# Spatial-gating stage: each unit's u and z projections run as one interleaved matmul stream over two alternating pairs of PSUM banks

A Trainium2 kernel in raw Bass, reviewed for correctness before it was run.

## The reference

~~~python
import math
import jax, jax.numpy as jnp
from jax import lax
import numpy as np
D_MODEL = 1024
BATCH = 1
SEQ = 512
DEPTH = 2
EPS = 1e-6
DA_HEADS = 8
DA_QK_DIM = 64
DA_V_DIM = 2 * DA_QK_DIM
DA_WIDTH = DA_HEADS * DA_V_DIM
Q_BLOCK = 128
ML_HEADS = 4
ML_QK_DIM = 128
ML_V_DIM = 256
ML_WIDTH = ML_HEADS * ML_V_DIM
ML_CHUNK = 128
CONV_WIDTH = 4
SG_GROUPS = 8
SG_CHUNK = 128
SG_WIDTH = 2 * D_MODEL
SG_GROUP_DIM = SG_WIDTH // SG_GROUPS
EVEN_SIZES = (
    DA_HEADS * 2 * DA_QK_DIM,
    DA_HEADS * 2 * DA_QK_DIM,
    DA_WIDTH,
    DA_WIDTH,
    2 * ML_HEADS * ML_QK_DIM,
    ML_WIDTH,
    ML_HEADS,
    ML_HEADS,
    ML_WIDTH,
    ML_WIDTH,
)
EVEN_IN = sum(EVEN_SIZES)
ODD_SIZES = (SG_WIDTH, SG_WIDTH, SG_WIDTH)
ODD_IN = sum(ODD_SIZES)
def _split(t, sizes):
    out, off = [], 0
    for n in sizes:
        out.append(t[..., off:off + n])
        off += n
    return out
def rmsnorm(x, g):
    xf = x.astype(jnp.float32)
    y = xf * lax.rsqrt(jnp.mean(xf * xf, axis=-1, keepdims=True) + EPS)
    return (y * g.astype(jnp.float32)).astype(x.dtype)
def causal_dwconv(x, w, b):
    S = x.shape[1]
    xp = jnp.pad(x, ((0, 0), (CONV_WIDTH - 1, 0), (0, 0)))
    return sum(w[j] * xp[:, j:j + S] for j in range(CONV_WIDTH)) + b
def diff_attention(q, k, v, lam):
    B, S = q.shape[:2]
    nb = S // Q_BLOCK
    qb = (q * DA_QK_DIM ** -0.5).reshape(B, nb, Q_BLOCK, DA_HEADS, 2, DA_QK_DIM)
    qb = qb.transpose(1, 0, 3, 4, 2, 5)
    kt = k.transpose(0, 2, 3, 1, 4)
    vt = v.transpose(0, 2, 1, 3)
    k_pos = jnp.arange(S)
    def block(args):
        qi, i = args
        s = jnp.einsum('bhcqd,bhckd->bhcqk', qi, kt).astype(jnp.float32)
        q_pos = i * Q_BLOCK + jnp.arange(Q_BLOCK)
        s = jnp.where(k_pos[None, :] <= q_pos[:, None], s, -jnp.inf)
        p = jax.nn.softmax(s, axis=-1)
        a = p[:, :, 0] - lam * p[:, :, 1]
        return jnp.einsum('bhqk,bhkv->bhqv', a.astype(vt.dtype), vt)
    o = lax.map(block, (qb, jnp.arange(nb)))
    return o.transpose(1, 0, 3, 2, 4).reshape(B, S, DA_HEADS, DA_V_DIM)
def mlstm_chunkwise(q, k, v, i_pre, f_pre):
    B, S, H, dk = q.shape
    dv = v.shape[-1]
    L = ML_CHUNK
    nc = S // L
    f32 = jnp.float32
    def chunks(t):
        t = t.astype(f32).reshape(B, nc, L, H, *t.shape[3:])
        return jnp.moveaxis(t, 3, 1)
    qc = chunks(q) * dk ** -0.5
    kc = chunks(k)
    vc = chunks(v)
    ic = chunks(i_pre)
    lf = jax.nn.log_sigmoid(chunks(f_pre))
    bcum = jnp.cumsum(lf, axis=-1)
    b_last = bcum[..., -1]
    g = b_last[..., None] - bcum + ic
    def step(carry, inp):
        C, n, m = carry
        bl, gs, ks, vs = inp
        m_new = jnp.maximum(bl + m, jnp.max(gs, axis=-1))
        decay = jnp.exp(bl + m - m_new)
        w = jnp.exp(gs - m_new[..., None])
        C_new = decay[..., None, None] * C + jnp.einsum('bhl,bhlk,bhlv->bhkv', w, ks, vs)
        n_new = decay[..., None] * n + jnp.einsum('bhl,bhlk->bhk', w, ks)
        return (C_new, n_new, m_new), (C, n, m)
    init = (jnp.zeros((B, H, dk, dv), f32), jnp.zeros((B, H, dk), f32), jnp.zeros((B, H), f32))
    xs = (jnp.moveaxis(b_last, 2, 0), jnp.moveaxis(g, 2, 0),
          jnp.moveaxis(kc, 2, 0), jnp.moveaxis(vc, 2, 0))
    _, (C_prev, n_prev, m_prev) = lax.scan(step, init, xs)
    C_prev = jnp.moveaxis(C_prev, 0, 2)
    n_prev = jnp.moveaxis(n_prev, 0, 2)
    m_prev = jnp.moveaxis(m_prev, 0, 2)
    causal = jnp.tril(jnp.ones((L, L), dtype=bool))
    log_d = bcum[..., :, None] - bcum[..., None, :] + ic[..., None, :]
    log_d = jnp.where(causal, log_d, -jnp.inf)
    log_inter = bcum + m_prev[..., None]
    m_t = jnp.maximum(log_inter, jnp.max(log_d, axis=-1))
    dmat = jnp.exp(log_d - m_t[..., None])
    inter_w = jnp.exp(log_inter - m_t)
    qk = jnp.einsum('bhctd,bhcsd->bhcts', qc, kc) * dmat
    num = (jnp.einsum('bhcts,bhcsv->bhctv', qk, vc)
           + inter_w[..., None] * jnp.einsum('bhctd,bhcdv->bhctv', qc, C_prev))
    den = jnp.sum(qk, axis=-1) + inter_w * jnp.einsum('bhctd,bhcd->bhct', qc, n_prev)
    h = num / jnp.maximum(jnp.abs(den), jnp.exp(-m_t))[..., None]
    h = jnp.moveaxis(h, 1, 3).reshape(B, S, H, dv)
    return h.astype(q.dtype)
def even_mixer(h, layer, w_in, b_igate, b_fgate, conv_w, conv_b,
               lambda_q1, lambda_k1, lambda_q2, lambda_k2, da_head_g, ml_head_g, w_out):
    B, S, _ = h.shape
    p = jnp.einsum('bsd,de->bse', h, w_in)
    da_q, da_k, da_v, da_z, ml_qk, ml_v, ml_i, ml_f, ml_o, ml_z = _split(p, EVEN_SIZES)
    f32 = jnp.float32
    lam_init = 0.8 - 0.6 * math.exp(-0.3 * layer)
    lam = (jnp.exp(jnp.dot(lambda_q1.astype(f32), lambda_k1.astype(f32)))
           - jnp.exp(jnp.dot(lambda_q2.astype(f32), lambda_k2.astype(f32))) + lam_init)
    o_a = diff_attention(da_q.reshape(B, S, DA_HEADS, 2, DA_QK_DIM),
                         da_k.reshape(B, S, DA_HEADS, 2, DA_QK_DIM),
                         da_v.reshape(B, S, DA_HEADS, DA_V_DIM), lam)
    o_a = rmsnorm(o_a, da_head_g) * (1.0 - lam_init)
    y_a = o_a.reshape(B, S, DA_WIDTH) * jax.nn.silu(da_z)
    qk = jax.nn.silu(causal_dwconv(ml_qk, conv_w, conv_b))
    ml_q, ml_k = _split(qk, (ML_HEADS * ML_QK_DIM, ML_HEADS * ML_QK_DIM))
    hm = mlstm_chunkwise(ml_q.reshape(B, S, ML_HEADS, ML_QK_DIM),
                         ml_k.reshape(B, S, ML_HEADS, ML_QK_DIM),
                         ml_v.reshape(B, S, ML_HEADS, ML_V_DIM),
                         ml_i + b_igate, ml_f + b_fgate)
    hm = hm * jax.nn.sigmoid(ml_o).reshape(B, S, ML_HEADS, ML_V_DIM)
    hm = rmsnorm(hm, ml_head_g)
    y_b = hm.reshape(B, S, ML_WIDTH) * jax.nn.silu(ml_z)
    y = jnp.concatenate([y_a, y_b], axis=-1)
    return jnp.einsum('bse,ed->bsd', y, w_out)
def odd_mixer(h, sg_norm_g, w_in, w_spatial, b_spatial, w_out):
    B, S, _ = h.shape
    nc = S // SG_CHUNK
    p = jnp.einsum('bsd,de->bse', h, w_in)
    u, v, z = _split(p, ODD_SIZES)
    u = jax.nn.gelu(u)
    v = rmsnorm(jax.nn.gelu(v), sg_norm_g)
    vg = v.reshape(B, nc, SG_CHUNK, SG_GROUPS, SG_GROUP_DIM)
    causal = jnp.tril(jnp.ones((SG_CHUNK, SG_CHUNK), dtype=w_spatial.dtype))
    wm = w_spatial * causal
    vs = jnp.einsum('gts,bcsgd->bctgd', wm, vg) + b_spatial.T[None, None, :, :, None]
    y = u * vs.reshape(B, S, SG_WIDTH) * jax.nn.silu(z)
    return jnp.einsum('bse,ed->bsd', y, w_out)
def first_inputs(seed: int = 0) -> dict:
    key = jax.random.key(seed)
    ks = jax.random.split(key, 24)
    f32 = jnp.float32
    def nrm(k, shape, scale):
        return jax.random.normal(k, shape, f32) * scale
    def gain(k, n):
        return 1.0 + 0.05 * jax.random.normal(k, (n,), f32)
    return {
        "x": nrm(ks[0], (BATCH, SEQ, D_MODEL), 1.0),
        "l0_pre_g": gain(ks[1], D_MODEL),
        "l0_w_in": nrm(ks[2], (D_MODEL, EVEN_IN), D_MODEL ** -0.5),
        "l0_b_igate": nrm(ks[3], (ML_HEADS,), 0.1),
        "l0_b_fgate": 3.0 + nrm(ks[4], (ML_HEADS,), 0.5),
        "l0_conv_w": nrm(ks[5], (CONV_WIDTH, 2 * ML_HEADS * ML_QK_DIM), CONV_WIDTH ** -0.5),
        "l0_conv_b": nrm(ks[6], (2 * ML_HEADS * ML_QK_DIM,), 0.02),
        "l0_lambda_q1": nrm(ks[7], (DA_QK_DIM,), 0.1),
        "l0_lambda_k1": nrm(ks[8], (DA_QK_DIM,), 0.1),
        "l0_lambda_q2": nrm(ks[9], (DA_QK_DIM,), 0.1),
        "l0_lambda_k2": nrm(ks[10], (DA_QK_DIM,), 0.1),
        "l0_da_head_g": gain(ks[11], DA_V_DIM),
        "l0_ml_head_g": gain(ks[12], ML_V_DIM),
        "l0_w_out": nrm(ks[13], (DA_WIDTH + ML_WIDTH, D_MODEL), (DA_WIDTH + ML_WIDTH) ** -0.5),
        "l0_post_g": gain(ks[14], D_MODEL),
        "l1_pre_g": gain(ks[15], D_MODEL),
        "l1_w_in": nrm(ks[16], (D_MODEL, ODD_IN), D_MODEL ** -0.5),
        "l1_sg_norm_g": gain(ks[17], SG_WIDTH),
        "l1_w_spatial": nrm(ks[18], (SG_GROUPS, SG_CHUNK, SG_CHUNK), SG_CHUNK ** -0.5),
        "l1_b_spatial": 1.0 + nrm(ks[19], (SG_GROUPS, SG_CHUNK), 0.1),
        "l1_w_out": nrm(ks[20], (SG_WIDTH, D_MODEL), SG_WIDTH ** -0.5),
        "l1_post_g": gain(ks[21], D_MODEL),
    }
def first_block(x, l0_pre_g, l0_w_in, l0_b_igate, l0_b_fgate, l0_conv_w, l0_conv_b,
              l0_lambda_q1, l0_lambda_k1, l0_lambda_q2, l0_lambda_k2, l0_da_head_g,
              l0_ml_head_g, l0_w_out, l0_post_g,
              l1_pre_g, l1_w_in, l1_sg_norm_g, l1_w_spatial, l1_b_spatial, l1_w_out, l1_post_g):
    layers = [
        (l0_pre_g, l0_post_g, (l0_w_in, l0_b_igate, l0_b_fgate, l0_conv_w, l0_conv_b,
                               l0_lambda_q1, l0_lambda_k1, l0_lambda_q2, l0_lambda_k2,
                               l0_da_head_g, l0_ml_head_g, l0_w_out)),
        (l1_pre_g, l1_post_g, (l1_sg_norm_g, l1_w_in, l1_w_spatial, l1_b_spatial, l1_w_out)),
    ]
    h = x
    for l in range(DEPTH):
        pre_g, post_g, params = layers[l]
        hn = rmsnorm(h, pre_g)
        if l % 2 == 0:
            y = even_mixer(hn, l, *params)
        else:
            y = odd_mixer(hn, *params)
        h = h + rmsnorm(y, post_g)
    return h
DEPTH_2 = 1
N_META = 16
CONV_WIDTH_2 = 3
D_CONV = D_MODEL
CONV_GROUPS = 16
SB_HEAD_DIM = 64
SB_HEADS = 16
D_ATTN = SB_HEADS * SB_HEAD_DIM
N_BRANCH = 2
D_IN = 3 * D_CONV + 3 * D_ATTN + N_BRANCH * D_MODEL
D_FF = 2816
RMS_EPS = 1e-6
def rms_norm(x, g):
    xf = x.astype(jnp.float32)
    y = xf * lax.rsqrt(jnp.mean(xf * xf, axis=-1, keepdims=True) + RMS_EPS)
    return (y * g.astype(jnp.float32)).astype(x.dtype)
def causal_dwconv_2(x, w):
    k, c = w.shape
    return lax.conv_general_dilated(
        x, w.reshape(k, 1, c).astype(x.dtype),
        window_strides=(1,), padding=[(k - 1, 0)],
        dimension_numbers=("NWC", "WIO", "NWC"),
        feature_group_count=c)
def stick_breaking_attention(q, k, v):
    seq_len = q.shape[1]
    scale = 1.0 / math.sqrt(q.shape[-1])
    bounds = [(0, N_META)] + [(s, min(s + Q_BLOCK, seq_len))
                              for s in range(N_META, seq_len, Q_BLOCK)]
    outs = []
    for q0, q1 in bounds:
        qb = q[:, q0:q1]
        kb = k[:, :q1]
        vb = v[:, :q1].astype(jnp.float32)
        z = jnp.einsum("bqhd,bkhd->bhqk", qb, kb,
                       preferred_element_type=jnp.float32) * scale
        t_idx = jnp.arange(q0, q1)[:, None]
        s_idx = jnp.arange(q1)[None, :]
        causal = s_idx < t_idx
        log_beta = jax.nn.log_sigmoid(z)
        log_fail = jnp.where(causal, log_beta - z, 0.0)
        survive = lax.cumsum(log_fail, axis=3, reverse=True) - log_fail
        a = jnp.where(causal, jnp.exp(log_beta + survive), 0.0)
        o = jnp.einsum("bhqk,bkhd->bqhd", a, vb)
        outs.append(o.astype(v.dtype))
    return jnp.concatenate(outs, axis=1)
def hybrid_mixer(xn, w_in, conv_w_mix, w_proj_conv, w_proj_attn, b_gate, w_out):
    bsz, seq_len, _ = xn.shape
    h = xn @ w_in
    splits = np.cumsum([D_CONV, D_CONV, D_CONV, D_ATTN, D_ATTN, D_ATTN, D_MODEL])
    b_c, c_c, h_c, q, k, v, g_conv, g_attn = jnp.split(h, list(splits), axis=-1)
    y_conv = b_c * causal_dwconv_2(c_c * h_c, conv_w_mix)
    branch_conv = y_conv @ w_proj_conv
    hd = (bsz, seq_len, SB_HEADS, SB_HEAD_DIM)
    o = stick_breaking_attention(q.reshape(hd), k.reshape(hd), v.reshape(hd))
    branch_attn = o.reshape(bsz, seq_len, D_ATTN) @ w_proj_attn
    gate_conv = jax.nn.sigmoid(g_conv + b_gate[0])
    gate_attn = jax.nn.sigmoid(g_attn + b_gate[1])
    merged = gate_conv * branch_conv + gate_attn * branch_attn
    return merged @ w_out
def conv_gated_mlp(xn, w_up_gate, conv_w_ffn, w_down):
    u, g = jnp.split(xn @ w_up_gate, 2, axis=-1)
    u = causal_dwconv_2(u, conv_w_ffn)
    return (jax.nn.gelu(u) * g) @ w_down
def second_inputs(seed: int = 0) -> dict:
    key = jax.random.key(seed)
    ks = jax.random.split(key, 16)
    f32 = jnp.float32
    def normal(k, shape, scale):
        return jax.random.normal(k, shape, f32) * scale
    def gain(k):
        return 1.0 + normal(k, (DEPTH_2, D_MODEL), 0.05)
    return {
        "x": normal(ks[0], (BATCH, SEQ, D_MODEL), 1.0),
        "meta_tokens": normal(ks[1], (N_META, D_MODEL), 1.0),
        "g_pre_mix": gain(ks[2]),
        "w_in": normal(ks[3], (DEPTH_2, D_MODEL, D_IN), D_MODEL ** -0.5),
        "conv_w_mix": normal(ks[4], (DEPTH_2, CONV_WIDTH_2, D_CONV), CONV_WIDTH_2 ** -0.5),
        "w_proj_conv": normal(ks[5], (DEPTH_2, D_CONV, D_MODEL), D_CONV ** -0.5),
        "w_proj_attn": normal(ks[6], (DEPTH_2, D_ATTN, D_MODEL), D_ATTN ** -0.5),
        "b_gate": normal(ks[7], (DEPTH_2, N_BRANCH, D_MODEL), 0.02),
        "w_out": normal(ks[8], (DEPTH_2, D_MODEL, D_MODEL), D_MODEL ** -0.5),
        "g_post_mix": gain(ks[9]),
        "g_pre_ffn": gain(ks[10]),
        "w_up_gate": normal(ks[11], (DEPTH_2, D_MODEL, 2 * D_FF), D_MODEL ** -0.5),
        "conv_w_ffn": normal(ks[12], (DEPTH_2, CONV_WIDTH_2, D_FF), CONV_WIDTH_2 ** -0.5),
        "w_down": normal(ks[13], (DEPTH_2, D_FF, D_MODEL), D_FF ** -0.5),
        "g_post_ffn": gain(ks[14]),
    }
def second_block(x, meta_tokens, g_pre_mix, w_in, conv_w_mix, w_proj_conv, w_proj_attn,
              b_gate, w_out, g_post_mix, g_pre_ffn, w_up_gate, conv_w_ffn, w_down,
              g_post_ffn):
    bsz = x.shape[0]
    meta = jnp.broadcast_to(meta_tokens[None].astype(x.dtype), (bsz, N_META, D_MODEL))
    h = jnp.concatenate([meta, x], axis=1)
    for layer in range(DEPTH_2):
        mix = hybrid_mixer(rms_norm(h, g_pre_mix[layer]), w_in[layer], conv_w_mix[layer],
                           w_proj_conv[layer], w_proj_attn[layer], b_gate[layer],
                           w_out[layer])
        h = h + rms_norm(mix, g_post_mix[layer])
        ffn = conv_gated_mlp(rms_norm(h, g_pre_ffn[layer]), w_up_gate[layer],
                             conv_w_ffn[layer], w_down[layer])
        h = h + rms_norm(ffn, g_post_ffn[layer])
    return h[:, N_META:, :]
def setup_inputs(seed=0):
    out = dict(first_inputs(seed))
    for name, value in second_inputs(seed + 1).items():
        if name != "x":
            out[name + "_2"] = value
    return out
def reference(
    x, l0_pre_g, l0_w_in, l0_b_igate, l0_b_fgate, l0_conv_w, l0_conv_b, l0_lambda_q1,
    l0_lambda_k1, l0_lambda_q2, l0_lambda_k2, l0_da_head_g, l0_ml_head_g, l0_w_out, l0_post_g,
    l1_pre_g, l1_w_in, l1_sg_norm_g, l1_w_spatial, l1_b_spatial, l1_w_out, l1_post_g,
    meta_tokens_2, g_pre_mix_2, w_in_2, conv_w_mix_2, w_proj_conv_2, w_proj_attn_2, b_gate_2,
    w_out_2, g_post_mix_2, g_pre_ffn_2, w_up_gate_2, conv_w_ffn_2, w_down_2, g_post_ffn_2,
):
    x = first_block(
        x, l0_pre_g, l0_w_in, l0_b_igate, l0_b_fgate, l0_conv_w, l0_conv_b, l0_lambda_q1,
        l0_lambda_k1, l0_lambda_q2, l0_lambda_k2, l0_da_head_g, l0_ml_head_g, l0_w_out,
        l0_post_g, l1_pre_g, l1_w_in, l1_sg_norm_g, l1_w_spatial, l1_b_spatial, l1_w_out,
        l1_post_g,
    )
    return second_block(
        x, meta_tokens_2, g_pre_mix_2, w_in_2, conv_w_mix_2, w_proj_conv_2, w_proj_attn_2,
        b_gate_2, w_out_2, g_post_mix_2, g_pre_ffn_2, w_up_gate_2, conv_w_ffn_2, w_down_2,
        g_post_ffn_2,
    )
_drawn_inputs = setup_inputs
def setup_inputs(seed=0):
    import zlib
    import numpy as np
    out = dict(_drawn_inputs(seed))
    spreads = {}
    factors = {'l0_b_igate': 64.0,
     'l0_conv_b': 3.16,
     'l0_lambda_q2': 5.565,
     'l0_lambda_k2': 27.493,
     'b_gate_2': 8.0,
     'l0_lambda_q1': 64.0,
     'l0_lambda_k1': 64.0}
    for name, (base, spread) in spreads.items():
        noise = np.random.default_rng([zlib.crc32(name.encode()), seed]).standard_normal(out[name].shape)
        drawn = base * np.exp(spread * noise) if base else spread * noise
        out[name] = __import__('jax').numpy.asarray(drawn.astype(out[name].dtype))
    for name, factor in factors.items():
        out[name] = (out[name] * factor).astype(out[name].dtype)
    return out
~~~

## The kernel before

This version passed the check below.

Parts that the change does not touch are left out, as marked.

~~~python
import math
from contextlib import ExitStack
import concourse.bass as bass
from concourse import mybir
ALU = mybir.AluOpType
ACT = mybir.ActivationFunctionType
F32 = mybir.dt.float32
F32R = mybir.dt.float32r
BF16 = mybir.dt.bfloat16
AX_X = mybir.AxisListType.X
P = 128
EPS = 1e-6
MASKED = -1e30
LAM_INIT = 0.8 - 0.6 * math.exp(-0.3 * 0)
NSLOT = 4
AHEAD = 3
def weight_slot(const, it, per):
    assert per % NSLOT == 0
    return (const + NSLOT - 1) % NSLOT, const // NSLOT + (per // NSLOT) * it
def need(eng, sem, n):
    if not (isinstance(n, int) and n <= 0):
        eng.wait_ge(sem, n)
# ... lines 23 to 41 left out
):
    _, T, D = x.shape
    KD = D // P
    NT = T // P
    NM = meta_tokens_2.shape[0]
    TF = NM + T
    MA = 4
    A0 = NM - MA
    TA = TF - A0
    QD = l0_lambda_q1.shape[0]
    HD = D // (2 * QD)
    HM = l0_b_igate.shape[0]
    KW = l0_conv_w.shape[0]
    KF = w_down_2.shape[1] // P
    HS = D // QD
    KW2 = conv_w_mix_2.shape[1]
    NP = KD
    SG = l1_w_spatial.shape[0]
    GROWS = 32 + HM
# ... lines 61 to 73 left out
    ROWS = [
# ... lines 75 to 94 left out
    N_FIRST_LOADS, N_ROW_LOADS = len(ROWS[0]) + 4 + 2, len(ROWS[1]) + len(ROWS[2])
    with ExitStack() as ctx:
        def sem(name):
            return ctx.enter_context(nc.semaphore(name))
# ... lines 99 to 152 left out
        X = region(2 * KD * TF * 4)
        x_hi = sb(X, "x_hi", [P, KD, TF], F32R)
        x_lo = sb(X, "x_lo", [P, KD, TF], F32R)
        A = region(2 * KD * TA * 4)
        B = region(2 * KD * TA * 4)
        W = region(nc.sbuf_usable_end - place[0] - 64)
# ... lines 159 to 171 left out
        NORM_BYTES = w_[1] - w_[0]
# ... lines 173 to 223 left out
        VW = 2 * P + 2
# ... lines 225 to 246 left out
        AB = [A[0], A[0], B[2]]
# ... lines 248 to 254 left out
        X_ = again(X)
        c_hi = sb(X_, "c_hi", [P, KD, TA], F32R)
        c_lo = sb(X_, "c_lo", [P, KD, TA], F32R)
        X_ = again(X)
# ... lines 259 to 271 left out
        cx = sb(w_, "cx", [P, TA + KW2 - 1])
        cv = sb(w_, "cv", [P, TA])
        s_e = sb(w_, "s_e", [P, TF])
        s_c = sb(w_, "s_c", [P, TF])
        s_a = sb(w_, "s_a", [P, TF])
        s_aT = sb(w_, "s_aT", [P, NT, P])
        s_aTm = sb(w_, "s_aTm", [NM, P])
        s_vmp = sb(w_, "s_vmp", [NM, 2, P])
        s_me = sb(w_, "s_me", [MA, HS * NM])
        s_mc = sb(w_, "s_mc", [MA, HS * NM])
        s_mT = sb(w_, "s_mT", [NM, HS * MA])
        yf = sb([A[0], A[0], B[2]], "yf", [P, KF, T])
        w_ = again(W, NORM_BYTES)
        f_u = sb(w_, "f_u", [P, 2, TA])
        f_c = sb(w_, "f_c", [P, 2, T])
        f_g = sb(w_, "f_g", [P, 2, T])
        f_hi = sb(w_, "f_hi", [P, 2, T], F32R)
        f_lo = sb(w_, "f_lo", [P, 2, T], F32R)
        ob = sb(again(A), "ob", [P, NT, D])
        def bank(name, n=1):
            return ctx.enter_context(nc.psum_tensor(name, [P, n, 512], F32))
        pj = bank("pj", 2)
        zz = bank("zz", 2)
        tt = bank("tt")
        oo = bank("oo")
        aux = bank("aux")
        rb = bank("rb")
        banks = [pj[:, 0, :], pj[:, 1, :], zz[:, 0, :], zz[:, 1, :], tt[:, 0, :], oo[:, 0, :], aux[:, 0, :], rb[:, 0, :]]
        x_in = [sem(f"x_in{t}") for t in range(NT)]
        raw_in = [sem(f"raw_in{s}") for s in range(NSLOT)]
        hi_done = sem("hi_done")
        lo_done = sem("lo_done")
        tile_done = sem("tile_done")
        act_chain = sem("act_chain")
        dve_chain = sem("dve_chain")
        S = sems("setup", "rows_in first_in meta_in zeros consts ones turned copied lam_step")
        N = sems("norm", "squared taken added summed mean power diag spread copied scaled rounded split residual")
        G = sems("gates", "copied moved_f step")
        DA = sems("diff", "qk v vturned vtok tanh zs scores nmax exp probs turned probsT pv square o sums mean power "
                          "diag spread y yhi ylo")
        ML = sems("mlstm", "conv_in conv silu_t qk v vturned vtok kturned ktok rows spread dmask enm products weights "
                           "update state den num tanh_o h square sums mean power diag spread_r tanh_z zs y yhi "
                           "ylo")
        SV = sems("spatial", "loaded masked turned half gelu sums mean power")
        SU = sems("gating", "gelu tanh z scaled mixed y yhi ylo")
        MX = sems("mix", "half q k v b c x g conv vturned vtok z log w a turned probsT pv o ychi yclo pc "
                         "meta_step ahi alo pa mhi mlo meta")
        GATE_STEP = {name: i + 1 for i, name in enumerate("f log rows weights turned columns".split())}
        LAM_STEP = {name: i + 1 for i, name in enumerate("dots products exp lam".split())}
        META_STEP = {name: i + 1 for i, name in enumerate(
            "even scores logs weights probs turned probsT values out".split())}
        FF = sems("ffn", "half u conv gelu y yhi ylo sum turned copied")
        out_stored = sem("out_stored")
        DIFF_COLS = (0, D, 2 * D, 3 * D)
        MQ, MK, MV, MG = 4 * D, 4 * D + HM * P, 5 * D, 6 * D
        MO = MG + 2 * HM
        MZ = MO + D
        MIX_COLS = (3 * D, 4 * D, 5 * D, 0, D, 2 * D, 6 * D, 7 * D)
        HALF = [slice(0, TA // 2), slice(TA // 2, TA)]
        FULL = [slice(0, TF // 2), slice(TF // 2, TF)]
        HN, FN = TA // 2, TF // 2
        ROUND_O = ((), (), (), (), (), (0, 1), (2, 3), (4, 5, 6))
        COPIED = (4, 5, 6, 7)
        def added(q):
            return (KD + 1) * q
        DOWN_ORDER = [KD - 2, KD - 1] + list(range(KD - 2))
        def weight_tile(w, c, r0=0):
            return w[r0:r0 + KD * P, bass.ds(c, P)].rearrange("(k p) n -> p k n", p=P)
        def column(name, k=0):
            r, at = col[name]
            return cols[r][:, bass.ds(at + k, 1)]
        block = ctx.enter_context(nc.Block())
        @block.sync
        def _(sp):
            for t in range(NT):
                sp.dma_start(xt[:, t, :], x[0, t * P:(t + 1) * P, :]).then_inc(x_in[t], 16)
            def fetch(n, it, per, src):
                slot, _ = weight_slot(n, it, per)
                sp.wait_ge(lo_done, n + per * it + 1)
                sp.dma_start(raw[:, slot], src).then_inc(raw_in[slot], 16)
            fetch(G_0, 0, 0, weight_tile(l0_w_in, MG))
# ... lines 353 to 396 left out
        def _(pool):
# ... lines 398 to 436 left out
            power(N["mean"], N["power"], 3)
            pool.wait_ge(ML["ylo"], 2 * HM)
            pool.wait_ge(N["summed"], 2)
            pool.dma_start(wsp[:], l1_w_spatial.rearrange("g t s -> t g s")).then_inc(SV["loaded"], 16)
            pool.dma_start(brow[:], l1_b_spatial.rearrange("(a g) t -> a g t", a=1)).then_inc(SV["loaded"], 16)
            pool.wait_ge(SV["loaded"], 32)
            pool.affine_select(out=wsp[:], in_=wsp[:], compare_op=ALU.is_ge, fill=0.0, base=0,
                               pattern=[[0, SG], [-1, P]], channel_multiplier=1).then_inc(SV["masked"], 1)
            power(SV["mean"], SV["power"], 1)
            for q, meta in ((3, 0), (4, NM), (5, MA), (6, MA), (7, 0)):
# ... lines 447 to 450 left out
        def _(act):
            link = Chain(act, act_chain)
            def split(n, it=0, per=0):
                slot, turn = weight_slot(n, it, per)
                act.wait_ge(raw_in[slot], 16 * turn + 16)
                act.wait_ge(tile_done, n + per * it + 1)
                act.activation(w_hi[:, slot], raw[:, slot], ACT.Copy).then_inc(hi_done, 1)
            def finished(n, it=0, per=0):
                act.wait_ge(tile_done, n + per * it + NSLOT + 1)
            def squares(q, c0, c1, ready):
                for k in range(KD):
# ... lines 462 to 464 left out
                    act.activation(sq[:, k % 2, c0:c1], h[:, k, c0:c1], ACT.Square).then_inc(N["squared"], 1)
            def spread(q, meta=0, scale=1.0):
                act.wait_ge(N["spread"], q + 1)
                if meta:
                    act.activation(rbs[:, NM - meta:NM], aux[:, 0, 16:16 + meta], ACT.Copy, scale=scale)
                act.activation(rbs[:, NM:TF], rb[:, 0, :], ACT.Copy, scale=scale).then_inc(N["copied"], 1)
            def round_x(r, c0, c1):
                for k in range(KD):
                    act.wait_ge(N["scaled"], KD * r + k + 1)
                    act.activation(x_hi[:, k, c0:c1], xn[:, k % 2, c0:c1], ACT.Copy).then_inc(N["rounded"], 1)
            for name, src in ROWS[0]:
# ... lines 476 to 514 left out
            def head(hd, par, proj=True, prev=True, prev2=True):
                for b in range(4):
# ... lines 517 to 522 left out
                    if b == 2 and prev2:
                        act.wait_ge(DA["pv"], (hd - 1) * NT)
                        act.activation(osq[:], oo[:, 0, :], ACT.Square).then_inc(DA["square"], 1)
                    if b == 3 and prev2:
                        act.wait_ge(DA["y"], hd - 1)
                        act.activation(y_hi[:, bass.ds(hd - 2, 1), :], ysb[:].unsqueeze(1), ACT.Copy).then_inc(DA["yhi"], 1)
                    if not proj:
                        continue
# ... lines 531 to 541 left out
                    else:
                        if prev:
                            act.wait_ge(DA["zs"], hd)
                        finished(D_0 + b, hd, 4)
                        act.activation(tz[:], pj[:, bk, :], ACT.Tanh, scale=0.5).then_inc(DA["tanh"], 1)
                    if not prev:
                        gate_steps(b)
# ... lines 549 to 555 left out
            def ml_tail(hd):
                for v in range(2):
                    act.wait_ge(ML["y"], hd * 2 + (v + 1))
                    act.activation(y_hi[:, bass.ds(hd * 2 + (KD + v), 1), :], m_y[:, v:v + 1, :],
                                   ACT.Copy).then_inc(ML["yhi"], 1)
            def ml_head(hd, tail=True):
                def begin(b):
# ... lines 563 to 575 left out
                act.wait_ge(ML["conv"], hd * 2 + 1)
                act.activation(m_tcv[:, 0, :], m_cvo[:, 0, :], ACT.Tanh, scale=0.5).then_inc(ML["silu_t"], 1)
                begin(2)
                act.wait_ge(ML["conv"], hd * 2 + 2)
                act.activation(m_tcv[:, 1, :], m_cvo[:, 1, :], ACT.Tanh, scale=0.5).then_inc(ML["silu_t"], 1)
                if tail:
                    act.wait_ge(ML["ylo"], hd * 2)
                finished(M_0 + 2, hd, 8)
                act.activation(m_vT[:, 0, :], bk(2), ACT.Copy).then_inc(ML["v"], 1)
# ... lines 585 to 590 left out
                ins.then_inc(ML["dmask"], 1)
                act.activation(m_enm[:], oo[:, 0, :], ACT.Exp, scale=-1.0).then_inc(ML["enm"], 1)
                finished(M_0 + 3, hd, 8)
                act.activation(m_vT[:, 1, :], bk(3), ACT.Copy).then_inc(ML["v"], 1)
                for v in range(2):
                    begin(4 + v)
                    finished(M_0 + 4 + v, hd, 8)
                    act.activation(m_to[:, v, :], bk(4 + v), ACT.Tanh, scale=0.5).then_inc(ML["tanh_o"], 1)
                begin(6)
                finished(M_0 + 6, hd, 8)
                act.activation(m_tr[:, 0, :], bk(6), ACT.Tanh, scale=0.5).then_inc(ML["tanh_z"], 1)
                begin(7)
                for v in range(2):
# ... lines 604 to 606 left out
                finished(M_0 + 7, hd, 8)
                act.activation(m_tr[:, 0, :], bk(7), ACT.Tanh, scale=0.5).then_inc(ML["tanh_z"], 1)
            ml_head(0, tail=False)
            with act.Fori(1, HM) as i:
                ml_head(i)
            ml_tail(HM - 1)
            def project(tile0, q, rounds):
                with act.Fori(0, rounds) as i:
                    for f in range(2):
# ... lines 616 to 619 left out
                        act.activation(sq[:, f, NM:TF], pj[:, f, :], ACT.Square).then_inc(N["squared"], 1)
                        act.activation(ybuf[:, bass.ds(i * 2 + f, 1), NM:TF], pj[:, f:f + 1, :],
                                       ACT.Copy).then_inc(N["taken"], 1)
            project(O_0, 1, KD // 2)
            squares(2, NM, TF, lambda k: (N["residual"], k + 1))
            round_x(1, NM, TF)
            def v_unit(c, i):
                split(V_0 + c + AHEAD, i, 4)
                for b in range(2):
                    if b == 0:
                        act.wait_ge(SV["half"], i * 2 + (c // 2 + 1))
                    else:
                        finished(V_0 + c + 1, i, 4)
                    act.activation(gv[:, bass.ds(i * 4 + c, 2), 2 * b:2 * b + 2, :].rearrange("p f t n -> p t f n"),
                                   pj[:, b, :].rearrange("p (t f n) -> p t f n", t=2, f=2),
                                   ACT.Gelu_apprx_tanh).then_inc(SV["gelu"], 1)
                split(V_0 + c + 1 + AHEAD, i, 4)
            with act.Fori(0, KD // 2) as i:
                v_unit(0, i)
                v_unit(2, i)
            def round_y(f):
                act.wait_ge(SU["y"], f + 1)
                act.activation(s_hi[:, bass.ds(f, 1), :], yb[:].unsqueeze(1), ACT.Copy).then_inc(SU["yhi"], 1)
            def uz(f, i, c, prev=True):
                split(U_0 + c + AHEAD, i, 4)
                if prev:
                    round_y(f - 1)
                finished(U_0 + c, i, 4)
                act.activation(ub[:], pj[:, (U_0 + c) % 2, :], ACT.Gelu_apprx_tanh).then_inc(SU["gelu"], 1)
                split(U_0 + c + 1 + AHEAD, i, 4)
                finished(U_0 + c + 1, i, 4)
                act.activation(zt[:], pj[:, (U_0 + c + 1) % 2, :], ACT.Tanh, scale=0.5).then_inc(SU["tanh"], 1)
            uz(0, 0, 0, prev=False)
            uz(1, 0, 2)
            with act.Fori(1, KD) as i:
                uz(i * 2, i, 0)
                uz(i * 2 + 1, i, 2)
            round_y(2 * KD - 1)
            project(R_0, 3, KD // 2)
            squares(4, 0, TF, lambda k: (N["residual"], KD + k + 1))
            spread(4, NM)
            round_x(2, 0, TF)
            def logs(pr, e):
                n = NM + (e % NT + 1) * P
                z = zz[:].rearrange("p b n -> p (b n)")[:, 512 - NM:512 - NM + n]
                if e in (6, 7):
                    act.preload_act_table_set("natural_log_exp_and_others")
                act.wait_ge(MX["z"], pr * 8 + (e + 1))
                link(act.activation(s_e[:, 0:n], z, ACT.Abs))
                link(act.activation(s_e[:, 0:n], s_e[:, 0:n], ACT.Exp, scale=-1.0))
                act.activation(s_e[:, 0:n], s_e[:, 0:n], ACT.Ln, bias=1.0).then_inc(MX["log"], 1)
            def weights(pr, e):
                n, j = NM + (e % NT + 1) * P, pr * 8 + e
                act.wait_ge(MX["w"], j + 1)
                need(act, MX["turned"], j)
                act.activation(s_a[:, 0:n], s_c[:, 0:n], ACT.Exp).then_inc(MX["a"], 1)
            def take(t, p, par, hf, first):
                if t == 0:
                    if not first and hf == 0:
# ... lines 679 to 772 left out
            def up(f, i, c, first=False):
# ... lines 774 to 784 left out
                act.wait_ge(FF["conv"], f + 1)
                act.activation(f_g[:, par, :], f_c[:, par, :], ACT.Gelu_apprx_tanh).then_inc(FF["gelu"], 1)
            up(0, 0, 0, first=True)
            up(1, 0, 2, first=True)
# ... lines 789 to 791 left out
            def round_f(k, c):
                act.wait_ge(FF["y"], k + 1)
                if not isinstance(k, int) or k >= 2:
                    act.wait_ge(tile_done, k + (N_0 - 2 + NSLOT + 1))
                act.activation(f_hi[:, c % 2, :], yf[:, bass.ds(k, 1), :].rearrange("p a t -> p (a t)"),
                               ACT.Copy).then_inc(FF["yhi"], 1)
            round_f(0, 0)
            round_f(1, 1)
# ... lines 800 to 809 left out
            for j, m in enumerate(DOWN_ORDER):
                act.wait_ge(FF["sum"], j + 1)
                if j >= 2:
                    act.wait_ge(N["added"], added(7) + j)
                act.activation(sq[:, j % 2, NM:TF], banks[m], ACT.Square).then_inc(N["squared"], 1)
            spread(7)
            for k in range(KD):
# ... lines 817 to 820 left out
        def _(pe):
            pe.sem_inc(tile_done, NSLOT)
            def product(n, it, per, dst, hi, lo, first=True, last=True, middle=None, ready=None):
                slot, _ = weight_slot(n, it, per)
                pe.wait_ge(lo_done, n + per * it + NSLOT + 1)
                for k in range(KD):
                    if k == KD // 2 and middle:
# ... lines 828 to 832 left out
                    ins = pe.matmul(dst, w_lo[:, slot, k, :], hi(k), start=False, stop=(last and k == KD - 1))
                ins.then_inc(tile_done, 1)
            def xh(k):
                return x_hi[:, k, NM:TF]
            def xl(k):
# ... lines 838 to 994 left out
            def ml_head(hd, tail=True):
# ... lines 996 to 1015 left out
                pe.wait_ge(ML["rows"], hd + 1)
                pe.matmul(tt[:, 0, :], m_sel[:], r_iw[:], start=True, stop=True).then_inc(ML["spread"], 1)
                pe.matmul(oo[:, 0, :], m_sel[:], r_mt[:], start=True, stop=True).then_inc(ML["spread"], 1)
                pe.matmul(zz[:, 0, :], m_sel[:], r_nm[:], start=True, stop=True)
                for c in range(NT):
# ... lines 1021 to 1068 left out
            with pe.Fori(1, HM) as i:
                ml_head(i)
            def project(tile0, q, banks_free, hi, lo, ready, middle=None):
                def run(i, first):
                    for f in range(2):
# ... lines 1074 to 1084 left out
                with pe.Fori(1, KD // 2) as i:
                    run(i, False)
            project(O_0, 1, lambda f: pe.wait_ge(ML["zs"], 2 * HM), y_hi, y_lo,
                    lambda k: pe.wait_ge(DA["ylo"], HD) if k < KD else pe.wait_ge(ML["ylo"], k - KD + 1),
                    middle=lambda: ml_spread(HM - 1))
            norm_sums(1)
# ... lines 1091 to 1093 left out
            def v_first():
                slot, _ = weight_slot(V_0, 0, 0)
                pe.wait_ge(lo_done, V_0 + NSLOT + 2)
                pe.wait_ge(N["squared"], 3 * KD)
                for k in range(KD):
                    pe.wait_ge(N["split"], KD + k + 1)
                    for t in range(NT):
# ... lines 1101 to 1108 left out
                        if t == 1 and k == KD - 1:
                            ins.then_inc(SV["half"], 1)
                ins.then_inc(tile_done, 2)
            def v_unit(c, i):
                n = V_0 + c
                slot, _ = weight_slot(n, i, 4)
                pe.wait_ge(lo_done, i * 4 + (n + NSLOT + 2))
                for t in range(NT):
                    dst = pj[:, t // 2, (t % 2) * 2 * P:(t % 2 + 1) * 2 * P]
                    tok = slice(NM + t * P, NM + (t + 1) * P)
                    if t % 2 == 0:
                        pe.wait_ge(SV["gelu"], i * 4 + (c - 1 + t // 2))
                    for k in range(KD):
                        pe.matmul(dst, x_hi[:, k, tok], w_hi[:, slot:slot + 2, k, :], start=(k == 0), stop=False)
                        pe.matmul(dst, x_lo[:, k, tok], w_hi[:, slot:slot + 2, k, :], start=False, stop=False)
                        ins = pe.matmul(dst, x_hi[:, k, tok], w_lo[:, slot:slot + 2, k, :], start=False,
                                        stop=(k == KD - 1))
                    if t == 1:
                        ins.then_inc(SV["half"], 1)
                ins.then_inc(tile_done, 2)
            v_first()
            v_unit(2, 0)
            with pe.Fori(1, KD // 2) as i:
                v_unit(0, i)
                v_unit(2, i)
            pe.wait_ge(SV["masked"], 1)
            for g in range(SG):
                ins = pe.transpose(zz[:, g // NT, (g % NT) * P:(g % NT + 1) * P], wsp[:, g, :], ident[:])
            ins.then_inc(SV["turned"], 1)
            for b, dst in enumerate((tt, oo)):
                ins = pe.matmul(dst[:, 0, :], ones[0:1, :], brow[:, b * NT:(b + 1) * NT, :], start=True, stop=True)
            ins.then_inc(SV["turned"], 1)
            def uz(f, i, c, first=False):
                if first:
                    pe.wait_ge(SV["gelu"], 2 * KD)
                else:
                    pe.wait_ge(SU["gelu"], f)
                product(U_0 + c, i, 4, pj[:, (U_0 + c) % 2, :], xh, xl)
                if not first:
                    pe.wait_ge(SU["z"], f)
                product(U_0 + c + 1, i, 4, pj[:, (U_0 + c + 1) % 2, :], xh, xl)
                pe.wait_ge(SU["scaled"], f + 1)
                for t in range(NT):
                    ins = pe.matmul(zz[:, c // 2, t * P:(t + 1) * P], gvs[:, c // 2, t, :], wspT[:, bass.ds(i, 1), :],
                                    start=True, stop=True)
                ins.then_inc(SU["mixed"], 1)
            uz(0, 0, 0, first=True)
            uz(1, 0, 2)
            with pe.Fori(1, KD) as i:
                uz(i * 2, i, 0)
                uz(i * 2 + 1, i, 2)
            project(R_0, 3, lambda f: pe.wait_ge(SU["z" if f == (U_0 + 1) % 2 else "gelu"], 2 * KD), s_hi, s_lo,
                    lambda k: pe.wait_ge(SU["ylo"], k + 1))
            norm_sums(3)
            norm_spread(3)
            norm_sums(4, NM)
            norm_spread(4, NM)
            def halves(n, it, per, half_done, hi, lo, at, width, free, ready=None, middle=None):
                if ready:
                    for hf in range(2):
                        free(hf)
                    toks = [slice(at + hf * width, at + (hf + 1) * width) for hf in range(2)]
                    abreast(ready, [(n, pj[:, hf, 0:width], hi, lo, toks[hf], tile_done if hf else half_done)
                                    for hf in range(2)])
                    return
                slot, _ = weight_slot(n, it, per)
                pe.wait_ge(lo_done, n + per * it + NSLOT + 1)
                for hf in range(2):
                    free(hf)
                    if hf and middle:
                        middle()
                    tok = slice(at + hf * width, at + (hf + 1) * width)
                    dst = pj[:, hf, 0:width]
                    for k in range(KD):
                        pe.matmul(dst, w_hi[:, slot, k, :], hi[:, k, tok], start=(k == 0), stop=False)
                        pe.matmul(dst, w_hi[:, slot, k, :], lo[:, k, tok], start=False, stop=False)
                        ins = pe.matmul(dst, w_lo[:, slot, k, :], hi[:, k, tok], start=False, stop=(k == KD - 1))
                    ins.then_inc(tile_done if hf else half_done, 1)
            def item_scores(pr, e, par):
                c, qt = e // NT, e % NT
# ... lines 1189 to 1216 left out
            def pair(p, par, kind="in", prev=True, prev2=True, first=False):
                for t in range(8):
# ... lines 1219 to 1240 left out
                    if kind == "in":
                        ready = (lambda k: pe.wait_ge(N["split"], 2 * KD + k + 1)) if first and t == 0 else None
                        at, width = (0, FN) if t in (1, 2) else (A0, HN)
                        halves(P_0 + t, p, 8, MX["half"], x_hi, x_lo, at, width, free, ready=ready,
                               middle=turn_v if t == 3 else None)
                    else:
                        ready = (lambda k: pe.wait_ge(MX["yclo"], k + 1)) if t == 0 else None
                        halves(C_0 + t, 0, 0, MX["half"], c_hi, c_lo, 0, HN, free, ready=ready)
                        meta_queries(t)
# ... lines 1250 to 1308 left out
            for f in range(KD):
# ... lines 1310 to 1316 left out
                halves(W_0 + f, 0, 0, MX["half"], m_hi, m_lo, 0, HN, free,
                       ready=None if f else (lambda k: pe.wait_ge(MX["mlo"], k + 1)))
            norm_sums(5, MA)
            norm_spread(5, MA)
            norm_sums(6, MA)
            norm_spread(6, MA)
            def up(f, i, c, first=False):
                def free(hf):
                    pe.wait_ge(FF["u"], f * 2 + (hf - 1))
                if first and c == 0:
                    abreast(lambda k: pe.wait_ge(N["split"], 3 * KD + k + 1),
                            [(F_0, pj[:, 0, 0:HN], x_hi, x_lo, slice(A0, A0 + HN), FF["half"]),
                             (F_0, pj[:, 1, 0:HN], x_hi, x_lo, slice(A0 + HN, TF), tile_done),
# ... lines 1330 to 1340 left out
            def down(n, i, c):
                slot, _ = weight_slot(N_0 + c, i, 4)
                pe.wait_ge(lo_done, n + (N_0 + NSLOT + 1))
                pe.wait_ge(FF["ylo"], n + 1)
                first, last = isinstance(n, int) and n == 0, isinstance(n, int) and n == KF - 1
# ... lines 1346 to 1371 left out
        def _(dve):
# ... lines 1373 to 1521 left out
            def head(hd, par, proj=True, prev=True, prev2=True):
                for b in range(4):
# ... lines 1524 to 1542 left out
                    if b == 2 and prev2:
                        dve.wait_ge(DA["square"], hd - 1)
                        dve.tensor_copy(o_sb[:], oo[:, 0, :]).then_inc(DA["o"], 1)
                        dve.wait_ge(DA["sums"], hd - 1)
                        dve.tensor_scalar(ms[:, 0:NT], aux[:, 0, 0:NT], 1.0 / P, EPS, ALU.mult,
                                          ALU.add).then_inc(DA["mean"], 1)
                    if b == 3 and prev2:
                        dve.wait_ge(DA["spread"], hd - 1)
                        link(dve.scalar_tensor_tensor(ysb[:], o_sb[:], gda[:], rb[:, 0, :], ALU.mult, ALU.mult))
                        dve.tensor_tensor(ysb[:], ysb[:], zs[:, par, :], ALU.mult).then_inc(DA["y"], 1)
                        dve.wait_ge(DA["yhi"], hd - 1)
                        dve.tensor_tensor(y_lo[:, bass.ds(hd - 2, 1), :], ysb[:].unsqueeze(1),
                                          y_hi[:, bass.ds(hd - 2, 1), :].bitcast(F32),
                                          ALU.subtract).then_inc(DA["ylo"], 1)
                    if b == 3 and proj:
                        dve.wait_ge(DA["vturned"], hd + 1)
                        if prev2:
                            dve.wait_ge(DA["pv"], (hd - 1) * NT)
                        dve.tensor_copy(vtok[:, par].rearrange("p a b -> p (a b)"), aux[:, 0, :]).then_inc(DA["vtok"], 1)
                        dve.wait_ge(DA["tanh"], hd + 1)
                        dve.scalar_tensor_tensor(zs[:, par, :], tz[:], 1.0, pj[:, (D_0 + 3) % 2, :], ALU.add,
                                                 ALU.mult).then_inc(DA["zs"], 1)
# ... lines 1565 to 1575 left out
            QSCALE = P ** -0.5
            def ml_tail(hd):
# ... lines 1578 to 1582 left out
                for v in range(2):
                    blk = bass.ds(hd * 2 + (KD + v), 1)
                    dve.wait_ge(ML["yhi"], hd * 2 + (v + 1))
                    dve.tensor_tensor(y_lo[:, blk, :], m_y[:, v:v + 1, :], y_hi[:, blk, :].bitcast(F32),
                                      ALU.subtract).then_inc(ML["ylo"], 1)
            def conv(hd, c):
                blk = hd + c * HM
# ... lines 1590 to 1672 left out
            def ml_diagonals(hd):
                dve.wait_ge(ML["power"], hd + 1)
                diagonals(m_dg_hi, m_dg_lo, ML["diag"])
            dve.wait_ge(DA["ylo"], HD)
            ml_head(0, tail=False)
            with dve.Fori(0, HM - 1) as i:
# ... lines 1679 to 1682 left out
            ml_tail(HM - 1)
            def project(tile0, q, rounds):
                dve.memset(acc[:], 0.0).then_inc(N["added"], 1)
                with dve.Fori(0, rounds) as i:
# ... lines 1687 to 1694 left out
            residual(1, 0, "post0", NM, TF)
            mean_squares(2)
            scale_x(2, 1, "pre1", NM, TF)
            def v_unit(c, i):
                split(V_0 + c + AHEAD, i, 4)
                for b in range(2):
                    dve.wait_ge(SV["gelu"], i * 4 + (c + b + 1))
                    for t in (2 * b, 2 * b + 1):
                        v = gv[:, bass.ds(i * 4 + c, 2), t, :]
                        unused = (vb, yb)[b][:, (t % 2) * 2 * P:(t % 2 + 1) * 2 * P]
                        ins = dve.scalar_tensor_tensor(unused.rearrange("p (f n) -> p f n", f=2), v, 1.0, v,
                                                       ALU.mult, ALU.mult,
                                                       accum_out=vss[:, t, bass.ds(i * 2 + c // 2, 1)])
                ins.then_inc(SV["sums"], 1)
                dve.wait_ge(SV["sums"], i * 2 + (c // 2 + 1))
                split(V_0 + c + 1 + AHEAD, i, 4)
            with dve.Fori(0, KD // 2) as i:
                v_unit(0, i)
                v_unit(2, i)
            dve.wait_ge(SV["sums"], KD)
            link(dve.tensor_reduce(vsum[:], vss[:], AX_X, ALU.add))
            dve.tensor_scalar(ms[:, 0:NT], vsum[:], 1.0 / (2 * D), EPS, ALU.mult, ALU.add).then_inc(SV["mean"], 1)
            dve.wait_ge(SV["power"], 1)
            dve.wait_ge(SV["turned"], 1)
            dve.tensor_copy(wspT[:].rearrange("p g t -> p (g t)"), zz[:].rearrange("p b n -> p (b n)"))
            dve.wait_ge(SV["turned"], 2)
            dve.tensor_copy(bsp[:, 0:NT, :].rearrange("p g t -> p (g t)"), tt[:, 0, :])
            dve.tensor_copy(bsp[:, NT:SG, :].rearrange("p g t -> p (g t)"), oo[:, 0, :])
            def rest_y(f):
                dve.wait_ge(SU["yhi"], f + 1)
                dve.tensor_tensor(s_lo[:, bass.ds(f, 1), :], yb[:].unsqueeze(1), s_hi[:, bass.ds(f, 1), :].bitcast(F32),
                                  ALU.subtract).then_inc(SU["ylo"], 1)
            def uz(f, i, c, prev=True):
                split(U_0 + c + AHEAD, i, 4)
                if prev:
                    rest_y(f - 1)
                dve.tensor_tensor(gvs[:, c // 2], gv[:, bass.ds(f, 1), :, :].rearrange("p a t n -> p (a t) n"),
                                  rstd[:, 0:NT].unsqueeze(2).to_broadcast([P, NT, P]), ALU.mult).then_inc(SU["scaled"], 1)
                split(U_0 + c + 1 + AHEAD, i, 4)
                dve.wait_ge(SU["tanh"], f + 1)
                dve.scalar_tensor_tensor(zt[:], zt[:], 1.0, pj[:, (U_0 + c + 1) % 2, :], ALU.add,
                                         ALU.mult).then_inc(SU["z"], 1)
                dve.wait_ge(SU["z"], f + 1)
                link(dve.scalar_tensor_tensor(zt[:], zt[:], 0.5, ub[:], ALU.mult, ALU.mult))
                dve.wait_ge(SU["mixed"], f + 1)
                link(dve.scalar_tensor_tensor(
                    vb[:].rearrange("p (t n) -> p t n", t=NT), zz[:, c // 2, :].rearrange("p (t n) -> p t n", t=NT),
                    column("sg", f), bsp[:, bass.ds(i, 1), :].to_broadcast([P, NT, P]), ALU.mult, ALU.add))
                dve.tensor_tensor(yb[:], vb[:], zt[:], ALU.mult).then_inc(SU["y"], 1)
            uz(0, 0, 0, prev=False)
            uz(1, 0, 2)
            with dve.Fori(0, KD - 1) as i:
                link.loop(i, 4)
                uz(i * 2 + 2, i + 1, 0)
                uz(i * 2 + 3, i + 1, 2)
            link.done(KD - 1)
            rest_y(2 * KD - 1)
            project(R_0, 3, KD // 2)
            mean_squares(3)
            residual(3, 1, "post1", NM, TF)
            mean_squares(4, NM)
            scale_x(4, 2, "pre2", 0, TF)
            link(dve.memset(cx[:, 0:KW2 - 1], 0.0))
            def finished(n, it=0, per=0):
                dve.wait_ge(tile_done, n + per * it + NSLOT + 1)
            def weights(pr, e):
                n, j = NM + (e % NT + 1) * P, pr * 8 + e
                z = zz[:].rearrange("p b n -> p (b n)")[:, 512 - NM:512 - NM + n]
# ... lines 1763 to 1767 left out
            def copy_turned(pr, e):
# ... lines 1769 to 1772 left out
                dve.tensor_copy(s_aT[:, 0:qt + 1, :].rearrange("p a b -> p (a b)"),
                                tt[:, 0, 0:(qt + 1) * P]).then_inc(MX["probsT"], 1)
            def copy_o(pr):
                dve.wait_ge(MX["pv"], pr * 8 + 8)
                dve.tensor_copy(oT[:, bass.ds(pr, 1), MA:TA], oo[:, 0:1, :]).then_inc(MX["o"], 1)
            def gated(g, f, hf, done):
                dve.scalar_tensor_tensor(gates[:, g, f, HALF[hf]], gates[:, g, f, HALF[hf]], 1.0, pj[:, hf, 0:HN],
# ... lines 1780 to 1902 left out
            def up(f, i, c, first=False):
                par = c // 2
                split(F_0 + c + AHEAD, i, 4)
                if not first:
                    dve.wait_ge(FF["gelu"], f - 1)
                dve.wait_ge(FF["u"], f * 2 + 2)
                def taps(j):
# ... lines 1910 to 1954 left out
_INS = ["x", "l0_pre_g", "l0_w_in", "l0_b_igate", "l0_b_fgate", "l0_conv_w", "l0_conv_b", "l0_lambda_q1",
# ... lines 1956 to 1959 left out
_OUTS = [((1, 512, 1024), "float32")]
def kernel(**inputs):
# ... lines 1962 to 1967 left out
    for name in _INS:
        a = _np.ascontiguousarray(inputs[name])
        arrays[f"in_{name}_dram"] = a
        args.append(nc.dram_tensor(f"in_{name}_dram", a.shape, _mybir.dt.from_np(a.dtype), kind="ExternalInput").ap())
    for i, (shape, dtype) in enumerate(_OUTS):
        dt = _mybir.dt.from_np(_np.dtype(dtype))
        args.append(nc.dram_tensor(f"out_{i}_dram", shape, dt, kind="ExternalOutput").ap())
# ... lines 1975 to 1979 left out
~~~

## The change

The change runs the u and z projections of each gating unit side by side: for every k the PE issues both tiles' matmuls and signals both tiles at the end with `ins.then_inc(tile_done, 2)`. Units alternate between the pair `pj[0]`/`pj[1]` and the pair `tt`/`oo` through `UZ_BANKS[c // 2]`. The PE can therefore project unit f while ScalarE and VectorE are still evacuating unit f-1, and it waits only for unit f-2. The waits before the next projection and the read of z on VectorE are adjusted to match.

~~~diff
--- before.py
+++ after.py
@@ -295,8 +295,9 @@
         tt = bank("tt")
         oo = bank("oo")
         aux = bank("aux")
         rb = bank("rb")
+        UZ_BANKS = ((pj[:, 0, :], pj[:, 1, :]), (tt[:, 0, :], oo[:, 0, :]))
         banks = [pj[:, 0, :], pj[:, 1, :], zz[:, 0, :], zz[:, 1, :], tt[:, 0, :], oo[:, 0, :], aux[:, 0, :], rb[:, 0, :]]
         x_in = [sem(f"x_in{t}") for t in range(NT)]
         raw_in = [sem(f"raw_in{s}") for s in range(NSLOT)]
         hi_done = sem("hi_done")
@@ -312,9 +313,9 @@
         ML = sems("mlstm", "conv_in conv silu_t qk v vturned vtok kturned ktok rows spread dmask enm products weights "
                            "update state den num tanh_o h square sums mean power diag spread_r tanh_z zs y yhi "
                            "ylo")
         SV = sems("spatial", "loaded masked turned half gelu sums mean power")
-        SU = sems("gating", "gelu tanh z scaled mixed y yhi ylo")
+        SU = sems("gating", "banks gelu tanh z scaled mixed y yhi ylo")
         MX = sems("mix", "half q k v b c x g conv vturned vtok z log w a turned probsT pv o ychi yclo pc "
                          "meta_step ahi alo pa mhi mlo meta")
         GATE_STEP = {name: i + 1 for i, name in enumerate("f log rows weights turned columns".split())}
         LAM_STEP = {name: i + 1 for i, name in enumerate("dots products exp lam".split())}
@@ -643,13 +644,13 @@
             def uz(f, i, c, prev=True):
                 split(U_0 + c + AHEAD, i, 4)
                 if prev:
                     round_y(f - 1)
-                finished(U_0 + c, i, 4)
-                act.activation(ub[:], pj[:, (U_0 + c) % 2, :], ACT.Gelu_apprx_tanh).then_inc(SU["gelu"], 1)
                 split(U_0 + c + 1 + AHEAD, i, 4)
                 finished(U_0 + c + 1, i, 4)
-                act.activation(zt[:], pj[:, (U_0 + c + 1) % 2, :], ACT.Tanh, scale=0.5).then_inc(SU["tanh"], 1)
+                u, z = UZ_BANKS[c // 2]
+                act.activation(ub[:], u, ACT.Gelu_apprx_tanh).then_inc(SU["gelu"], 1)
+                act.activation(zt[:], z, ACT.Tanh, scale=0.5).then_inc(SU["tanh"], 1)
             uz(0, 0, 0, prev=False)
             uz(1, 0, 2)
             with act.Fori(1, KD) as i:
                 uz(i * 2, i, 0)
@@ -1138,16 +1139,28 @@
             for b, dst in enumerate((tt, oo)):
                 ins = pe.matmul(dst[:, 0, :], ones[0:1, :], brow[:, b * NT:(b + 1) * NT, :], start=True, stop=True)
             ins.then_inc(SV["turned"], 1)
             def uz(f, i, c, first=False):
-                if first:
+                u, z = UZ_BANKS[c // 2]
+                if not first:
+                    pe.wait_ge(SU["gelu"], f - 1)
+                    pe.wait_ge(SU["z"], f - 1)
+                elif c == 0:
                     pe.wait_ge(SV["gelu"], 2 * KD)
                 else:
-                    pe.wait_ge(SU["gelu"], f)
-                product(U_0 + c, i, 4, pj[:, (U_0 + c) % 2, :], xh, xl)
-                if not first:
-                    pe.wait_ge(SU["z"], f)
-                product(U_0 + c + 1, i, 4, pj[:, (U_0 + c + 1) % 2, :], xh, xl)
+                    pe.wait_ge(SU["banks"], 1)
+                n = U_0 + c
+                su, sz = weight_slot(n, i, 4)[0], weight_slot(n + 1, i, 4)[0]
+                pe.wait_ge(lo_done, i * 4 + (n + NSLOT + 2))
+                for k in range(KD):
+                    a, b = k == 0, k == KD - 1
+                    pe.matmul(u, w_hi[:, su, k, :], xh(k), start=a, stop=False)
+                    pe.matmul(z, w_hi[:, sz, k, :], xh(k), start=a, stop=False)
+                    pe.matmul(u, w_hi[:, su, k, :], xl(k), start=False, stop=False)
+                    pe.matmul(z, w_hi[:, sz, k, :], xl(k), start=False, stop=False)
+                    pe.matmul(u, w_lo[:, su, k, :], xh(k), start=False, stop=b)
+                    ins = pe.matmul(z, w_lo[:, sz, k, :], xh(k), start=False, stop=b)
+                ins.then_inc(tile_done, 2)
                 pe.wait_ge(SU["scaled"], f + 1)
                 for t in range(NT):
                     ins = pe.matmul(zz[:, c // 2, t * P:(t + 1) * P], gvs[:, c // 2, t, :], wspT[:, bass.ds(i, 1), :],
                                     start=True, stop=True)
@@ -1156,9 +1169,9 @@
             uz(1, 0, 2)
             with pe.Fori(1, KD) as i:
                 uz(i * 2, i, 0)
                 uz(i * 2 + 1, i, 2)
-            project(R_0, 3, lambda f: pe.wait_ge(SU["z" if f == (U_0 + 1) % 2 else "gelu"], 2 * KD), s_hi, s_lo,
+            project(R_0, 3, lambda f: pe.wait_ge(SU["z" if f else "gelu"], 2 * KD - 1), s_hi, s_lo,
                     lambda k: pe.wait_ge(SU["ylo"], k + 1))
             norm_sums(3)
             norm_spread(3)
             norm_sums(4, NM)
@@ -1718,9 +1731,9 @@
             dve.wait_ge(SV["turned"], 1)
             dve.tensor_copy(wspT[:].rearrange("p g t -> p (g t)"), zz[:].rearrange("p b n -> p (b n)"))
             dve.wait_ge(SV["turned"], 2)
             dve.tensor_copy(bsp[:, 0:NT, :].rearrange("p g t -> p (g t)"), tt[:, 0, :])
-            dve.tensor_copy(bsp[:, NT:SG, :].rearrange("p g t -> p (g t)"), oo[:, 0, :])
+            dve.tensor_copy(bsp[:, NT:SG, :].rearrange("p g t -> p (g t)"), oo[:, 0, :]).then_inc(SU["banks"], 1)
             def rest_y(f):
                 dve.wait_ge(SU["yhi"], f + 1)
                 dve.tensor_tensor(s_lo[:, bass.ds(f, 1), :], yb[:].unsqueeze(1), s_hi[:, bass.ds(f, 1), :].bitcast(F32),
                                   ALU.subtract).then_inc(SU["ylo"], 1)
@@ -1731,9 +1744,9 @@
                 dve.tensor_tensor(gvs[:, c // 2], gv[:, bass.ds(f, 1), :, :].rearrange("p a t n -> p (a t) n"),
                                   rstd[:, 0:NT].unsqueeze(2).to_broadcast([P, NT, P]), ALU.mult).then_inc(SU["scaled"], 1)
                 split(U_0 + c + 1 + AHEAD, i, 4)
                 dve.wait_ge(SU["tanh"], f + 1)
-                dve.scalar_tensor_tensor(zt[:], zt[:], 1.0, pj[:, (U_0 + c + 1) % 2, :], ALU.add,
+                dve.scalar_tensor_tensor(zt[:], zt[:], 1.0, UZ_BANKS[c // 2][1], ALU.add,
                                          ALU.mult).then_inc(SU["z"], 1)
                 dve.wait_ge(SU["z"], f + 1)
                 link(dve.scalar_tensor_tensor(zt[:], zt[:], 0.5, ub[:], ALU.mult, ALU.mult))
                 dve.wait_ge(SU["mixed"], f + 1)
~~~

## The check

The check is the build for the chip, then a run in the instruction-level simulator with its race detector on. The run must end, and the outputs must be finite and agree with the reference within bounds. The ways it can end:

A. it passes
B. a data race: two accesses to the same memory (SBUF, PSUM or DRAM) that nothing orders, a PSUM bank conflict among them
C. a semaphore race: a wait that different increments can meet, or an increment or clear that is not ordered with a wait and can change what the wait sees
D. deadlock or hang: instructions wait on each other for ever, whether the build finds the cycle, the simulator stops, or the run times out
E. NaN or inf turns up in an output or on the way
F. wrong values: finite, but they differ from the reference by more than the check allows
G. a read of memory that was never written or still holds another tile's data, or an access out of bounds
H. the build refuses the kernel: no space, an operand or instruction that the hardware rules do not allow, or a check of the builder such as low-precision accumulation
I. the chip stops the program with an error

## The review, before the run

**`tt`/`oo` at their first use.** This is the place that deserves the least trust. DVE copies the spatial bias out of both banks and now signals `SU["banks"]`. The PE branch that waits for it needs `first=True` and `c != 0`, but the call is still `uz(1, 0, 2)`. Unit 1 therefore takes `if not first` and waits for `gelu >= 0` and `z >= 0`, so the new semaphore is never waited on.

The copies are ordered all the same:
- Unit 0 on the PE ends with `pe.wait_ge(SU["scaled"], f + 1)`, that is `scaled >= 1`. DVE raises it in `uz(0, 0, 0, prev=False)`, after both `bsp` copies in its in-order queue.
- Unit 1 also waits for `lo_done >= U_0 + 8`, which is tile U_0+3. DVE splits that tile at the start of its unit 0, again after the copies.
- The passing version already relied on `scaled >= 1` alone to protect `wspT` and `zz`, so in-order completion on DVE is accepted.

A wait for 0 is met at once. The helper `need` skips such waits, but nothing shown forbids them.

**Bank reuse inside the loop.** Unit f writes the pair of unit f-2. The PE waits for `gelu >= f - 1` and `z >= f - 1`, so units 0..f-2 are evacuated. Tanh, the other reader of z, precedes DVE's z product through `dve.wait_ge(SU["tanh"], f + 1)`. Parity holds: `i*2` goes with c=0 and `i*2+1` with c=2. Unit 0 still waits for `SV["gelu"] >= 2 * KD`, which covers both `pj` banks.

**`zz` and `gvs`.** The older `z >= f` wait is gone, but the mix into `zz[:, c // 2]` still follows `scaled >= f + 1`. DVE issues that after `rest_y(f - 1)`, so the linked `vb` read of `zz` in unit f-2 is complete. DVE overwrites `gvs[:, c // 2]` only after it has waited for `mixed` of unit f-2.

**`ub` and `zt`.** ACT overwrites them after `round_y(f - 1)`, which waits for `SU["y"] >= f`. This is unchanged.

**Weight slots and counts.** Let n be the unit's first tile, iteration included.
- PE waits for `lo_done >= n + 6`, so tiles n and n+1 are both split. Tile n+1 is split at the start of unit f-1, and the V stage has already split up to U_0+2.
- ACT's `split(n+3)` needs `tile_done >= n + 4`, the end of unit f-1. `split(n+4)` needs n+5, and `finished(n+1)` needs n+6.
- The single increment of 2 moves the count from n+4 to n+6 and meets both. `v_unit` already counts this way.
- No slot is rewritten before its unit ends.

**Deadlock.** PE unit f needs ACT and DVE to have finished unit f-2 and done the first split of unit f-1. Its mix needs DVE's `scaled` for f, which needs ACT's first split and `round_y(f - 1)`. ACT's second split needs only the PE projections of f. No cycle appears, and SP's fetch of n+4 needs only tile n split.

**Leaving the loop.** There are 16 units. The last on `pj` is f=14, so `2 * KD - 1` = 15 is the right count for gelu on `pj[0]` and z on `pj[1]`. Unit 15's reads of `tt`/`oo` finish before `ylo` reaches 16. The R_0 projection waits for that at its last k, well before the mixer reuses those banks.

**Accumulation.** The two open groups lie in different 2 KiB banks, so one `start` does not clear the other's bits, as the Trainium skill's PSUM page requires. u stops one matmul before z, and matmuls complete in order, so the increment on z's last matmul covers u.

**Shapes and numerics.** Each bank view is [128, 512], matching `zt`, `ub` and `xh(k)`. The three products per k keep their order within each accumulator.

**Resources.** One more semaphore makes about 150, and no SBUF or PSUM is added.

Chances: A 90%, B 3%, C 1%, D 2%, E 0.5%, F 1%, G 0.5%, H 1.5%, I 0.5%.

Forecast: A

## The result

The version passed the check. It also gave the right result on a Trainium2 chip.

## Which parts matter

Each of these was run through the same check:

- the change without its part at lines 647 to 651 (from `finished(U_0 + c, i, 4)`) of the kernel before: failed with a data race ("PsumBankConflict: PSUM bank conflict (core 0): Activation READ(pj) and the earlier PE WRITE(pj) both use PSUM bank 1, partitions 0-31, and nothing orders them: the earlier instruction is PE instruction #3484 and engine Activation is only synchronized with PE instructions through #3476. Two engines may not access one 2048-byte PSUM bank within the same 32-partition quadrant at the same time, reads included and whether or not their bytes overlap (here partitions 0-127 on PE and 0-127 on Activation): the bank is one single-ported RAM per partition and the h")
- the change without its part at lines 1142 to 1149 (from `if first:`) of the kernel before: failed with a data race ("PsumBankConflict: PSUM bank conflict (core 0): PE WRITE(pj) and the earlier Activation READ(pj) both use PSUM bank 1, partitions 0-31, and nothing orders them: the earlier instruction is Activation instruction #385 and engine PE is only synchronized with Activation instructions through #384. Two engines may not access one 2048-byte PSUM bank within the same 32-partition quadrant at the same time, reads included and whether or not their bytes overlap (here partitions 0-127 on Activation and 0-127 on PE): the bank is one single-ported RAM per partition and")

## Why

The change passed the simulator check and gave the right result on a Trainium2 chip. Two runs with a part left out show what its main parts carry.

**Writer and readers had to move together.** The PE now writes a unit's u and z into `UZ_BANKS[c // 2]`, and ScalarE and VectorE read the same entry. The slot use tells where they were before. `w_hi[:, slot:slot + 2, k, :]` is used with c = 0 and c = 2, so V_0 must be odd. The V stage uses 4 tiles in each of 4 trips, which makes U_0 odd too. The old `(U_0 + c) % 2` therefore put u in `pj[:, 1]` and z in `pj[:, 0]`, and the new pair swaps them.

- With the old ScalarE part kept, every unit still reads `pj`. The new PE protects `pj` only against the readers of unit f-2. A unit with c = 2 then reads `pj` while the next unit writes it. The run failed on bank 1, "Activation READ(pj) and the earlier PE WRITE(pj)".
- With the old PE part kept, u still goes to bank 1 behind `pe.wait_ge(SU["gelu"], f)`. The new ScalarE code raises `gelu` on its read of `pj[:, 0]` and reads bank 1 in the Tanh after it. The report fits: the PE is synchronized "through #384" and the conflicting read is #385.

**Bank reuse.** Unit f waits for `SU["gelu"]` and `SU["z"]` to reach f - 1, so units 0..f-2 are evacuated. By the code, the PE is already past `scaled >= f` by then. VectorE raises that in unit f-1, after all of its unit f-2. The two waits thus look implied by the earlier one; leaving them out was not run.

**First use of `tt` and `oo`.** The call is `uz(1, 0, 2)`, so `first` is False and the branch with `pe.wait_ge(SU["banks"], 1)` is never reached. The bias copies are ordered by `pe.wait_ge(SU["scaled"], f + 1)` in unit 0. VectorE raises `scaled` after both `bsp` copies in its queue. The new semaphore orders nothing in this program, and the race detector accepted the order without it.

**Counts.** With n the unit's first tile, the PE waits for `lo_done >= n + 6`, so tiles n and n+1 are split. `ins.then_inc(tile_done, 2)` takes the count from n+4 to n+6. That meets ScalarE's `split` of tile n+4, which needs n+5, and `finished(U_0 + c + 1, i, 4)`, which needs n+6. An increment of 1 would leave unit 0 at n+5, and ScalarE's `finished` in unit 0 would be met only by the increment of the PE's unit 1, whose projection can still run. ScalarE's `finished` in unit 1 would then need the increment of the PE's unit 3. Before unit 3 the PE waits in unit 2 for `scaled >= 3`, which VectorE raises only after `y` of unit 1, and so after the Gelu and Tanh behind that `finished`. By the code the kernel would stop; not run.

**Accumulation.** The two open groups are in different banks. The Trainium skill's PSUM page says that a first matmul clears the written-bits of its own 2 KiB bank only. Two open groups in one bank could lose a partial sum without an error; not run.

**Leaving the loop.** The last unit on `pj` is f = 14, so 15 is the right count. The lambda was changed to match the swap: u in bank 0, z in bank 1. `scaled >= 16` in unit 15 seems to cover these reads as well; not run.

Most of the body of `project` is left out above, as are the later PE writes to `tt` and `oo`; for those only the pass speaks. Nothing shown says whether the change saves time.

## On a chip

This version gave the right result on a Trainium2 chip, so correctness on the one run reported is settled; speed is not shown. The Trainium skill's PSUM page says that accesses by two engines to one bank and quadrant at the same time raise an error, and near the edge of the overlap may give wrong data without one, so it is the order found in the code and by the race detector that carries over to other runs.

## The review in hindsight

The forecast was right. Two steps decided it. The first was the count of bank reuse: "Unit f writes the pair of unit f-2", with both readers of z covered through `tanh` and `z`.

The second was following the call arguments. The review saw that `uz(1, 0, 2)` never reaches the wait on `SU["banks"]`, and it did not stop at the dead semaphore. It looked for another order and found `scaled >= 1`, raised after both copies.

One thing was left unworked. The review never found the parity of U_0. It therefore did not state that u and z had swapped banks inside `pj`, although it checked the new pairing at the loop's end. The two runs with a part left out turn on that swap and on the alternation between pairs. The review also credits bank reuse to the two new waits alone, while `scaled` of the unit before already seems to imply them. Neither point changes the result. The chances of 3% for a race and 2% for a deadlock named the letters most worth checking.

## What to carry to other kernels

When accumulators move to alternating PSUM banks, check that the writer and every reader take the bank from the same expression: with either the PE part or the ScalarE part left as it was, the run failed with a bank conflict. A semaphore raised on one read does not cover a later read of another bank; in the second run the PE was ordered behind ScalarE only up to the instruction before the conflicting read.
